# A change to a kernel

A Trainium2 kernel in Tile for eight cores. Each change is traced through the code before it is run; then its result is given, and at the end why.

## The inputs

From the reference program:

~~~python
D_MODEL = 1024
BATCH = 1
SEQ = 256
DEPTH = 1
CHUNK = 64
D_MIX = D_MODEL
RWKV_HEAD = 64
D_RWKV = D_MIX // 2
RWKV_HEADS = D_RWKV // RWKV_HEAD
W_LORA = 64
A_LORA = 64
V_LORA = 32
G_LORA = 160
D_RWKV_IN = 3 * D_RWKV + W_LORA + A_LORA + G_LORA
RWKV_GN_EPS = 64e-5
D_GLA = D_MIX - D_RWKV
GLA_HEADS = 4
GLA_DV = D_GLA // GLA_HEADS
GLA_DK = GLA_DV // 2
GLA_GATE_RANK = 16
GLA_GATE_NORMALIZER = 16.0
D_GLA_IN = 2 * GLA_HEADS * GLA_DK + D_GLA + GLA_GATE_RANK + D_GLA
D_IN = D_RWKV_IN + D_GLA_IN
RMS_EPS = 1e-6
N_EXPERTS = 32
TOP_K = 4
D_FF = D_MODEL
SWIGLU_LIMIT = 7.0
SWIGLU_ALPHA = 1.702
MOE_BLOCK = 256
DEEPNORM_ALPHA = (2 * DEPTH) ** 0.25
DEEPNORM_BETA = (8 * DEPTH) ** -0.25
LN_EPS = 1e-5
kernel_name = 'hybrid_rwkv7_gla_moe_deepnorm'
~~~

The reference program's inputs, by name, type and shape, before any split over the cores:

~~~text
x: bfloat16 [1, 256, 1024]
ln_in_w: bfloat16 [1024]
ln_in_b: bfloat16 [1024]
w_in: bfloat16 [1, 1024, 3376]
rwkv_mu: bfloat16 [1, 1824]
rwkv_w0: bfloat16 [1, 512]
rwkv_w_up: bfloat16 [1, 64, 512]
rwkv_a0: bfloat16 [1, 512]
rwkv_a_up: bfloat16 [1, 64, 512]
rwkv_g_up: bfloat16 [1, 160, 512]
rwkv_k_k: bfloat16 [1, 512]
rwkv_k_a: bfloat16 [1, 512]
rwkv_r_k: bfloat16 [1, 512]
rwkv_gn_w: bfloat16 [1, 512]
rwkv_gn_b: bfloat16 [1, 512]
rwkv_v0: bfloat16 [0, 512]
rwkv_v_down: bfloat16 [0, 512, 32]
rwkv_v_up: bfloat16 [0, 32, 512]
gla_gk_up: bfloat16 [1, 16, 256]
gla_gk_b: bfloat16 [1, 256]
gla_norm_w: bfloat16 [1, 128]
w_out: bfloat16 [1, 1024, 1024]
ln1_w: bfloat16 [1, 1024]
ln1_b: bfloat16 [1, 1024]
router_w: bfloat16 [1, 1024, 32]
router_b: bfloat16 [1, 32]
exp_w1: bfloat16 [1, 32, 1024, 2048]
exp_b1: bfloat16 [1, 32, 2048]
exp_w2: bfloat16 [1, 32, 1024, 1024]
exp_b2: bfloat16 [1, 32, 1024]
ln2_w: bfloat16 [1, 1024]
ln2_b: bfloat16 [1, 1024]
~~~

## The kernel

This version passes the check below. Parts that the changes do not touch are left out, as marked.

~~~python
import math
from concourse import mybir
import concourse.bass as bass
BF = mybir.dt.bfloat16
F32 = mybir.dt.float32
I32 = mybir.dt.int32
ACT = mybir.ActivationFunctionType
ALU = mybir.AluOpType
C8 = ("core_a", "core_b", "hbm")
GROUPS = [list(range(8))]
ALPHA = 2.0 ** 0.25
CDEC = math.exp(-0.5)
CAP = 56
DBG = None
def input_shard_spec():
    return {
        "exp_w1": (None, C8, None, None),
        "exp_w2": (None, C8, None, None),
        "exp_b1": (None, C8, None),
        "rwkv_w0": (None, C8),
        "rwkv_a0": (None, C8),
        "rwkv_k_k": (None, C8),
        "rwkv_k_a": (None, C8),
        "rwkv_r_k": (None, C8),
        "rwkv_gn_w": (None, C8),
        "rwkv_gn_b": (None, C8),
        "rwkv_w_up": (None, None, C8),
        "rwkv_a_up": (None, None, C8),
        "rwkv_g_up": (None, None, C8),
        "gla_gk_up": (None, None, ("core_a", "core_b")),
        "gla_gk_b": (None, ("core_a", "core_b")),
        "gla_norm_w": (None, "hbm"),
    }
def kernel(tc, ins, outs):
    nc = tc.nc
    out = outs[0]
    def dbg(name, ap):
        if DBG is not None:
            DBG(nc, name, ap)
    def exchange(dst, src, **kw):
        with tc.collective(replica_groups=GROUPS, shared_outs=[dst], sems=1) as cc:
            (recv,) = cc.sems
            inc = cc.remote_dma_broadcast_einops(dst, src, remote_sem=recv, **kw)
            cc.wait_inc(recv, inc, acquire=[dst])
    def exchange2(pieces, **kw):
        with tc.collective(replica_groups=GROUPS, shared_outs=[d for d, _ in pieces], sems=len(pieces)) as cc:
            incs = [cc.remote_dma_broadcast_einops(d, s_, remote_sem=sem, **kw) for (d, s_), sem in zip(pieces, cc.sems)]
            for (d, _), sem, inc in zip(pieces, cc.sems, incs):
                cc.wait_inc(sem, inc, acquire=[d])
    from contextlib import ExitStack
    with ExitStack() as es:
        EA, EP, ES_ = mybir.EngineType.Activation, mybir.EngineType.PE, mybir.EngineType.SP
        order = es.enter_context(ExitStack())
        order.enter_context(tc.manual_schedule(engines={EA, EP, ES_}))
        wp = es.enter_context(tc.sbuf_pool(name="wp", bufs=1))
        cp = es.enter_context(tc.sbuf_pool(name="cp", bufs=1))
        atts = es.enter_context(ExitStack())
# ... lines 58 to 60 left out
        x_sb = p1.tile([128, 2, 1024], BF, name="x_sb")
        for a in range(2):
            nc.sync.dma_start(out=x_sb[:, a, :], in_=ins["x"][0, a * 128:(a + 1) * 128, :])
        ones_f = cp.tile([128, 128], F32, name="ones_f")
        nc.gpsimd.memset(ones_f[:], 1.0)
        ident = cp.tile([128, 128], BF, name="ident")
        nc.gpsimd.affine_select(out=ident[:], in_=ones_f[:], pattern=[[-1, 128]], compare_op=ALU.is_equal,
                                fill=0.0, base=0, channel_multiplier=1)
        dum = cp.tile([128, 512], BF, name="dum")
        nc.vector.memset(dum[:], 0.0)
        def warm(n, wb, dep=None):
            for i in range(n):
                m = nc.tensor.matmul(wb[:], dum[:, 0:128], dum[:], start=True, stop=True, skip_group_check=True)
                if i == 0 and dep is not None:
                    tc.add_manual_dep(m.ins, dep.ins.name,
                                      mybir.DependencyInfo(mybir.DependencyClass.Sync, mybir.DependencyReason.DATA),
                                      reason="placed behind this result")
        VEC0 = cp.tile([16, 128], BF, name="VEC0")
        VEC1 = cp.tile([16, 128], BF, name="VEC1")
        VEC2 = cp.tile([36, 128], BF, name="VEC2")
        nc.vector.memset(VEC1[:], 0.0)
        nc.vector.memset(VEC2[:], 0.0)
        VTM = cp.tile([128, 3], F32, name="VTM")
        nc.vector.memset(VTM[:], 0.0)
        vpid = nc.vector.partition_id()
        mu = ins["rwkv_mu"]
        def vrow(nm):
            v = ins[nm]
            return (v if len(v.shape) == 1 else v[0]).rearrange("(k p) -> k p", p=128)
# ... lines 90 to 93 left out
        MU3 = cp.tile([24, 64], BF, name="MU3")
# ... lines 95 to 98 left out
        W = p1.tile([128, 8, 688], BF, name="W")
        Wv = p1.tile([128, 8, 128], BF, name="Wv")
# ... lines 101 to 104 left out
        def wcols(c, start):
            nc.sync.dma_start(out=W[:, :, c:c + 64], in_=wv[:, :, bass.ds(start, 64)])
# ... lines 107 to 114 left out
        wup = p1.tile([64, 64], BF, name="wup")
        aup = p1.tile([128, 64], BF, name="aup")
        gup0 = p1.tile([128, 64], BF, name="gup0")
        gup1 = p1.tile([48, 64], BF, name="gup1")
        gkup = p1.tile([48, 64], BF, name="gkup")
# ... lines 120 to 123 left out
        nc.gpsimd.dma_start(out=VEC1[9:10, 0:64], in_=ins["rwkv_k_a"][0:1, :])
        nc.gpsimd.dma_start(out=VEC1[10:11, 0:64], in_=ins["rwkv_r_k"][0:1, :])
        nc.gpsimd.dma_start(out=wup[:], in_=ins["rwkv_w_up"][0])
        nc.gpsimd.dma_start(out=aup[64:128, :], in_=ins["rwkv_a_up"][0])
        nc.gpsimd.dma_start(out=gkup[32:48, :], in_=ins["gla_gk_up"][0])
        nc.gpsimd.dma_start(out=gup0[:], in_=ins["rwkv_g_up"][0, 0:128, :])
        nc.gpsimd.dma_start(out=gup1[0:32, :], in_=ins["rwkv_g_up"][0, 128:160, :])
        wo = ap_.tile([128, 1024], BF, name="wo")
        nc.sync.dma_start(out=wo[0:64, :], in_=ins["w_out"][0][bass.ds(pid * 64, 64), :])
        nc.sync.dma_start(out=wo[64:128, :], in_=ins["w_out"][0][bass.ds(pid * 64 + 512, 64), :])
        rw = cp.tile([128, 8, 32], BF, name="rw")
        rb = cp.tile([1, 32], BF, name="rb")
        b1 = cp.tile([16, 4, 128], BF, name="b1")
        b2 = cp.tile([32, 1024], BF, name="b2")
        ln2br = cp.tile([1, 1024], BF, name="ln2br")
        def late_params():
            nc.gpsimd.dma_start(out=VEC2[32:33, 0:64], in_=ins["rwkv_gn_w"][0:1, :])
            nc.gpsimd.dma_start(out=VEC2[33:34, 0:64], in_=ins["rwkv_gn_b"][0:1, :])
            nc.gpsimd.dma_start(out=VEC2[34:35, 64:128], in_=ins["gla_norm_w"][0:1, :])
            for i, nm in enumerate(("ln1_w", "ln1_b", "ln2_w", "ln2_b")):
                nc.gpsimd.dma_start(out=VEC2[8 * i:8 * i + 8, :], in_=vrow(nm))
            nc.gpsimd.dma_start(out=rw[:], in_=ins["router_w"][0].rearrange("(k p) e -> p k e", p=128))
            nc.gpsimd.dma_start(out=ln2br[:], in_=ins["ln2_b"][0:1, :])
            nc.gpsimd.dma_start(out=rb[:], in_=ins["router_b"][0:1, :])
            nc.gpsimd.dma_start(out=b1[:], in_=ins["exp_b1"][0].rearrange("e (m p) -> m e p", p=128))
            nc.gpsimd.dma_start(out=b2[:], in_=ins["exp_b2"][0])
        stream = []
        held = []
        def pump(n=None, dep=None):
            for i in range(len(held) if n is None else n):
                wload(*held.pop(0), dep=dep if i == 0 else None)
        def wload(dst, src, eng=None, dep=None):
            if eng == "hold":
                held.append((dst, src))
                return
            if eng is not None:
                eng.dma_start(out=dst, in_=src)
                return
            d = nc.sync.dma_start(out=dst, in_=src)
            if dep is not None:
                tc.add_manual_dep(d.ins, dep.ins.name,
                                  mybir.DependencyInfo(mybir.DependencyClass.Sync, mybir.DependencyReason.DATA),
                                  reason="behind the exchange")
            depth = 3
            if len(stream) >= depth:
                tc.add_manual_dep(d.ins, stream[-depth].ins.name,
                                  mybir.DependencyInfo(mybir.DependencyClass.Sync, mybir.DependencyReason.DATA),
                                  reason="bound the weight stream's queue depth")
            stream.append(d)
        w1d, w2d = ins["exp_w1"], ins["exp_w2"]
        def load_w1(e, tagsfx, sfx="", eng=None):
            src = w1d[0, e].rearrange("(k p) f -> p k f", p=128)
            ts = []
            for j in range(2):
                for gu in range(2):
                    t = wp.tile([128, 8, 512], BF, name=f"w1_{e}_{j}{gu}{sfx}", tag=f"w1_{tagsfx}_{j}{gu}")
                    c0 = gu * 1024 + j * 512
                    for kh in range(2):
                        wload(t[:, 4 * kh:4 * kh + 4, :], src[:, 4 * kh:4 * kh + 4, c0:c0 + 512], eng)
                    ts.append(t)
            return ts
        def load_w2(e, tagsfx, wp=wp, sfx="", eng=None):
            src = w2d[0, e].rearrange("(k p) f -> p k f", p=128)
            ts = []
            for j in range(2):
                t = wp.tile([128, 4, 1024], BF, name=f"w2_{e}_{j}{sfx}", tag=f"w2_{tagsfx}_{j}")
                for a, b in ((0, 2), (2, 4)):
                    wload(t[:, a:b, :], src[:, 4 * j + a:4 * j + b, :], eng)
                ts.append(t)
            return ts
        def load_w2_cols(e, tagsfx):
            src = w2d[0, e].rearrange("(k p) f -> p k f", p=128)
            ts = []
            for c in range(2):
                t = wp.tile([128, 8, 512], BF, name=f"w2c_{e}_{c}", tag=f"w2_{tagsfx}_{c}")
                for a, b in ((0, 4), (4, 8)) if c == 0 else ((0, 4), (4, 6), (6, 8)):
                    wload(t[:, a:b, :], src[:, a:b, c * 512:c * 512 + 512])
                ts.append(t)
            return ts
        W1 = [None] * 4
        W2 = [None] * 4
        for e in range(3):
            W1[e] = load_w1(e, e, eng="hold")
            if e < 2:
                W2[e] = load_w2(e, e, eng="hold")
        pump(23)
        def sel(t, in_, pattern, op, base, cm):
            nc.gpsimd.affine_select(out=t, in_=in_, pattern=pattern, compare_op=op, fill=0.0, base=base,
                                    channel_multiplier=cm)
        ones1k = cp.tile([128, 128], BF, name="ones1k")
        nc.vector.memset(ones1k[:], 1.0 / 1024)
        onesb = cp.tile([128, 128], BF, name="onesb")
        nc.vector.memset(onesb[:], 1.0)
        ones64 = cp.tile([64, 64], BF, name="ones64")
        nc.vector.memset(ones64[:], 1.0 / 64)
        cen64 = cp.tile([64, 64], BF, name="cen64")
        nc.vector.tensor_tensor(cen64[:], ident[0:64, 0:64], ones64[:], op=ALU.subtract)
        ones128 = cp.tile([128, 128], BF, name="ones128")
        nc.vector.memset(ones128[:], 1.0 / 128)
        reset = ap_.tile([128, 4, 64], F32, name="reset")
        nc.vector.memset(reset[:], 1.0)
        nc.vector.memset(reset[:, :, 0:1], 0.0)
        esc = cp.tile([128, 2], F32, name="esc")
# ... lines 227 to 230 left out
        smask = ap_.tile([64, 2, 64], F32, name="smask")
        sel(smask[:, 0, :], ones_f[0:64, 0:64], [[1, 64]], ALU.is_gt, 0, -1)
        sel(smask[:, 1, :], ones_f[0:64, 0:64], [[1, 64]], ALU.is_ge, 0, -1)
        gmask = ap_.tile([128, 64], F32, name="gmask")
        sel(gmask[64:128, :], ones_f[64:128, 0:64], [[1, 64]], ALU.is_ge, 0, -1)
        blk = []
        for bsz in (16, 32):
            m0 = ap_.tile([64, 64], F32, name=f"blk{bsz}")
# ... lines 239 to 241 left out
            sel(m3, m3, [[bsz, nb], [0, bsz]], ALU.is_ge, bsz - 1, -1)
            blk.append(m0)
        strictL = ap_.tile([64, 64], F32, name="strictL")
        sel(strictL[:], ones_f[0:64, 0:64], [[-1, 64]], ALU.is_gt, 0, 1)
        mU16 = ap_.tile([64, 64], F32, name="mU16")
        nc.gpsimd.tensor_tensor(mU16[:], smask[:, 0, :], blk[0][:], op=ALU.mult)
        mL = ap_.tile([64, 3, 64], F32, name="mL")
        nc.gpsimd.tensor_tensor(mL[:, 0, :], strictL[:], blk[0][:], op=ALU.mult)
        nc.gpsimd.tensor_tensor(mL[:, 1, :], strictL[:], blk[1][:], op=ALU.mult)
        nc.gpsimd.tensor_tensor(mL[:, 2, :], strictL[:], mL[:, 1, :], op=ALU.subtract)
        nc.gpsimd.tensor_tensor(mL[:, 1, :], mL[:, 1, :], mL[:, 0, :], op=ALU.subtract)
        late_params()
        inclb = cp.tile([128, 128], BF, name="inclb")
        sel(inclb[:], ones_f[:], [[1, 128]], ALU.is_ge, 0, -1)
        iota1 = cp.tile([128, 64], BF, name="iota1")
        nc.gpsimd.iota(iota1[:], pattern=[[1, 64]], base=1, channel_multiplier=0,
                       allow_small_or_imprecise_dtypes=True)
        nc.gpsimd.memset(iota1[:, CAP:64], 1000.0)
        xnT = p1.tile([128, 8, 256], BF, name="xnT")
        xo = cp.tile([128, 8, 32], F32, name="xo")
        VT0 = cp.tile([128, 16], F32, name="VT0")
        VT1 = cp.tile([128, 16], F32, name="VT1")
        VT = cp.tile([128, 36], F32, name="VT")
        BT = cp.tile([128, 4, 16], F32, name="BT")
        nc.scalar.preload_act_table_set("natural_log_exp_and_others")
        with ExitStack() as ps_es:
            pp = ps_es.enter_context(tc.psum_pool(name="psA", bufs=1))
            def bank(nm, dt=F32, tag="b", bufs=7):
                return pp.tile([128, 512 if dt == F32 else 1024], dt, name=nm, tag=tag, bufs=bufs)
            wb = pp.tile([128, 512], F32, name="wbA")
            warm(15, wb)
            xh = x_sb
            rs = ap_.tile([128, 2], F32, name="rs")
            mv = ap_.tile([128, 2, 2], F32, name="mv")
            for a in range(2):
                st = ap_.tile([128, 2, 6], F32, name=f"st{a}")
# ... lines 278 to 308 left out
            omu = ap_.tile([128, 6], F32, name="omu")
# ... lines 310 to 315 left out
            nc.vector.memset(omu[64:128, 3:4], 0.125)
            def proj(nm, c0, m):
                p = bank(nm)
                for i, k in enumerate((0, 4, 1, 5, 2, 6, 3, 7)):
                    nc.tensor.matmul(p[0:m, 0:256], W[:, k, c0:c0 + m], xnT[:, k, :], start=(i == 0), stop=(i == 7))
                return p
            def T(nm, dt=F32, p=128, pool=None, tag=None):
                pool = pool or ap_
                return pool.tile([p, 256], dt, name=nm, tag=tag or f"t_{nm}")
            def shift(nm, p, m, row, dsts):
                t = p1.tile([128, 257], F32, name=f"sh_{nm}", tag="sh", bufs=3)
                nc.vector.memset(t[:, 0:1], 0.0)
                nc.scalar.activation(t[0:m, 1:257], p[0:m, 0:256], ACT.Copy, scale=(VT1[0:m, row:row + 1] if row < 3 else VTM[0:m, row - 3:row - 2]))
                for (lo, hi, d) in dsts:
                    nc.vector.scalar_tensor_tensor(d, p[lo:hi, 0:256], omu[lo:hi, row:row + 1], t[lo:hi, 0:256],
                                                   op0=ALU.mult, op1=ALU.add)
# ... lines 332 to 353 left out
            BV = T("BV", BF)
# ... lines 355 to 357 left out
            KK = T("KK")
# ... lines 359 to 366 left out
            RQ = T("RQ")
# ... lines 368 to 374 left out
            Vg = ap_.tile([128, 4, 128], BF, name="Vg")
# ... lines 376 to 403 left out
            E = T("E", pool=p2); iE = T("iE", pool=p2); Pm = T("Pm", F32, 64, pool=p2)
# ... lines 405 to 411 left out
            omka = ap_.tile([64, 1], F32, name="omka")
# ... lines 413 to 416 left out
            AR = ap_.tile([128, 4, 2, 64], BF, name="AR")
# ... lines 418 to 427 left out
            rkb = ap_.tile([64, 64], BF, name="rkb")
# ... lines 429 to 441 left out
            N = ap_.tile([64, 4, 64], BF, name="N0", tag="tN", bufs=2)
            Y = ap_.tile([64, 4, 64], BF, name="Y0", tag="tY", bufs=2)
            Z = ap_.tile([64, 4, 64], BF, name="Z0", tag="tZ", bufs=2)
            AL = ap_.tile([64, 2, 4, 64], BF, name="AL")
# ... lines 446 to 462 left out
            bvt = ap_.tile([64, 4, 2, 64], BF, name="bvt")
            ktt = ap_.tile([64, 4, 64], BF, name="ktt")
            ket = ap_.tile([128, 4, 64], BF, name="ket")
            nc.scalar.copy(ket[64:128].rearrange("p c t -> p (c t)"), p_kt[64:128, 0:256])
            BQ = p2.tile([64, 4, 2, 64], BF, name="BQ")
            AkT = ap_.tile([64, 4, 2, 64], BF, name="AkT")
            scT = ap_.tile([128, 4, 64], BF, name="scT")
            RU = p2.tile([64, 4, 2, 64], BF, name="RU")
            def mm4(nm, lhs, rhs):
                p = bank(nm)
                for c in range(4):
                    nc.tensor.matmul(p[0:64, c * 64:c * 64 + 64], lhs[:, c], rhs[:, c], start=(c == 0), stop=True,
                                     skip_group_check=True)
                return p[0:64, 0:256].rearrange("p (c t) -> p c t", c=4)
            def nt(nm, tag, bufs=2):
                return ap_.tile([64, 4, 64], BF, name=nm, tag=tag, bufs=bufs)
# ... lines 479 to 512 left out
            for c in range(3):
                dec = E[64:128, c * 64 + 63:c * 64 + 64]
                sf = p2.tile([128, 128], F32, name=f"Sgf{c}", tag="Sgf", bufs=2)
# ... lines 516 to 521 left out
                Sg[c + 1] = p2.tile([128, 128], BF, name=f"Sgb{c}")
# ... lines 523 to 535 left out
            Z = Z3[:]
            D = ap_.tile([64, 4, 64], BF, name="D0")
            for mg in range(2):
# ... lines 539 to 542 left out
                H = p2.tile([64, 4, 64], BF, name=f"H{mg}")
# ... lines 544 to 568 left out
                Zn = p2.tile([64, 4, 64], BF, name=f"Zm{mg}")
                nc.vector.tensor_tensor(Zn[:], pz[0:64, 0:256].rearrange("p (c t) -> p c t", c=4), Z, op=ALU.add)
                if mg == 0:
# ... lines 572 to 575 left out
                    D1 = ap_.tile([64, 4, 64], BF, name="Dm")
                    nc.vector.tensor_tensor(D1[:], pdd[0:64, 0:256].rearrange("p (c t) -> p c t", c=4), D[:], op=ALU.add)
                    D = D1
                Z = Zn[:]
# ... lines 580 to 589 left out
            TT = Z
            dbg("TT", TT)
            UW = p2.tile([64, 4, 2, 64], BF, name="UW")
# ... lines 593 to 605 left out
            SX = lambda c: p_st[0:64, c * 64:c * 64 + 64]
# ... lines 607 to 609 left out
            PC = lambda c: E[0:64, c * 64 + 63:c * 64 + 64]
            Sb = [None] * 4
            Sb[1] = ap_.tile([64, 64], BF, name="Sb1")
# ... lines 613 to 619 left out
            MT = p2.tile([64, 2, 64], BF, name="MT")
# ... lines 621 to 627 left out
            for c in range(1, 3):
# ... lines 629 to 631 left out
                Sb[c + 1] = ap_.tile([64, 64], BF, name=f"Sb{c + 1}")
                nc.vector.tensor_scalar(Sb[c + 1][:], SX(c), PC(c), None, op0=ALU.mult)
                if c == 1:
                    Q = p2.tile([64, 3, 64], BF, name="Q")
# ... lines 636 to 639 left out
            Yc = ap_.tile([128, 256], BF, name="Yc")
# ... lines 641 to 667 left out
            mixs = p2.tile([128, 8, 8, 32], BF, name="mixs")
# ... lines 669 to 681 left out
            rwf = p2.tile([128, 8, 32], F32, name="rwf", tag="t_iE")
            nc.gpsimd.tensor_copy(rwf[:], rw[:])
            rbf = p2.tile([1, 32], F32, name="rbf")
# ... lines 685 to 690 left out
            lgb = p2.tile([32, 32], F32, name="lgb")
            nc.vector.tensor_copy(lgb[:], pl0[0:32, 0:32])
            warm(9, wb)
            mixr = p2.tile([128, 8, 256], BF, name="mixr")
# ... lines 695 to 701 left out
            zz1 = p2.tile([128, 8, 2, 32], BF, name="zz1")
            zf1 = p2.tile([128, 8, 32], F32, name="zf1", tag="t_ors")
# ... lines 704 to 713 left out
            v1 = p2.tile([128, 32], F32, name="v1")
# ... lines 715 to 724 left out
            zr1 = p2.tile([128, 8, 32], F32, name="zr1", tag="t_E")
            nc.vector.tensor_tensor(zr1[:], zf1[:], bt(v1[:]), op=ALU.mult)
            rst = p2.tile([32, 1], F32, name="rst")
            nc.vector.tensor_copy(rst[:], prs[0:32, 0:1])
            lg = p2.tile([32, 32], F32, name="lg")
            nc.vector.scalar_tensor_tensor(lg[:], pl[0:32, 0:32], rst[:], lgb[:], op0=ALU.mult, op1=ALU.add)
            top = p2.tile([32, 8], F32, name="top")
            nc.vector.max(out=top[:], in_=lg[:])
            nm = p2.tile([32, 1], F32, name="nm")
            nc.vector.tensor_scalar(nm[:], top[:, 0:1], -1.0, None, op0=ALU.mult)
            x1b = p2.tile([128, 8, 32], BF, name="x1b")
            nc.vector.tensor_tensor(x1b[:], zr1[:], bk_(8), op=ALU.add)
            xs = p2.tile([32, 1056], BF, name="xs")
# ... lines 738 to 741 left out
            ex = p2.tile([32, 32], F32, name="ex")
            nc.scalar.activation(ex[:], lg[:], ACT.Exp, bias=nm[:])
            den = p2.tile([32, 1], F32, name="den")
# ... lines 745 to 756 left out
            gT = p2.tile([32, 32], BF, name="gT")
# ... lines 758 to 762 left out
            res2 = cp.tile([128, 8, 2, 16], F32, name="res2")
# ... lines 764 to 770 left out
            xa = cp.tile([128, 2, 1056], BF, name="xa")
            exchange(xa[:], xs[:], repeat="R (j p) f -> S (R p) j f", sizes={"p": 16, "j": 2})
        atts.close()
        lp = es.enter_context(tc.sbuf_pool(name="lp", bufs=1))
        W2[2] = load_w2(2, 2, lp)
        with tc.psum_pool(name="psA2", bufs=1) as pp:
            def bank(nm, dt=F32, tag="b", bufs=7):
                return pp.tile([128, 512 if dt == F32 else 1024], dt, name=nm, tag=tag, bufs=bufs)
            wb = pp.tile([128, 512], F32, name="wbB")
            Gl = lp.tile([128, 2, 4], BF, name="Gl")
            Mb = lp.tile([128, 2, 4], BF, name="Mb")
# ... lines 782 to 789 left out
            cum = lp.tile([128, 2, 4], BF, name="cum")
            nc.vector.tensor_tensor(cum[:], pc[:, 0:8].rearrange("p (j e) -> p j e", j=2), Mb[:], op=ALU.mult)
            xe = lp.tile([128, 4, 8, CAP], BF, name="xe")
            GT = lp.tile([128, 4, 256], BF, name="GT")
            gs = lp.tile([128, 4], F32, name="gs")
            ob = [lp.tile([128, 512], BF, name=f"ob{i}") for i in range(2)]
            for t in ob:
                nc.gpsimd.memset(t[:], 0.0)
            def slots(iota, sfx):
                Sx = lp.tile([128, 2, 4, 64], BF, name=f"Sx{sfx}", tag="Sx")
                nc.vector.tensor_tensor(Sx[:, :, 0], iota[:].unsqueeze(1).broadcast_to([128, 2, 64]),
                                        cum[:, :, 0:1].broadcast_to([128, 2, 64]), op=ALU.is_equal)
                for j in range(2):
                    nc.vector.tensor_tensor(Sx[:, j, 1:4], iota[:].unsqueeze(1).broadcast_to([128, 3, 64]),
                                            cum[:, j, 1:4].unsqueeze(2).broadcast_to([128, 3, 64]), op=ALU.is_equal)
                return Sx
            Sx = slots(iota1, "0")
            M32 = lp.tile([128, 2, 32], BF, name="M32")
            nc.gpsimd.tensor_scalar(M32[:], xa[:, :, 1024:1056], 0.0, None, op0=ALU.is_gt)
            most = lp.tile([128, 1], I32, name="most")
            dw = lp.tile([128, 8, 128], BF, name="dw")
            for k in range(8):
                nc.gpsimd.tensor_scalar(dw[:, k, :], ident[:], VT[:, 16 + k:17 + k], None, op0=ALU.mult)
        def gather(pp2, Sx, e, tags, sfx):
            n = 8 // len(tags)
            for h, tag in enumerate(tags):
                px = pp2.tile([128, 512], F32, name=f"pxe{e}{h}{sfx}", tag=tag, bufs=2 if tag == "ph" else 1)
                for k in range(n):
                    for j in range(2):
                        nc.tensor.matmul(px[:, k * CAP:k * CAP + CAP], xa[:, j, (h * n + k) * 128:(h * n + k) * 128 + 128],
                                         Sx[:, j, e, 0:CAP], start=(k == 0 and j == 0), stop=(j == 1), skip_group_check=True)
                copy = (nc.vector.tensor_copy, nc.scalar.copy)[(e + h) % 2]
                copy(xe[:, e, h * n:h * n + n].rearrange("p k s -> p (k s)"), px[:, 0:n * CAP])
        def scatter(pp2, Sx, tags, sfx):
            pg = pp2.tile([128, 1024], BF, name=f"pg{sfx}", tag=tags[0], bufs=1)
            pgs = pp2.tile([128, 512], F32, name=f"pgs{sfx}", tag=tags[1], bufs=1)
            for e in range(4):
                for j in range(2):
                    for h in range(2):
                        hs = slice(h * 64, h * 64 + 64)
                        nc.tensor.matmul(pgs[hs, e:e + 1], Sx[:, j, e], Gl[:, j, e:e + 1], start=(e == 0 and j == 0),
                                         stop=(j == 1), skip_group_check=True)
                        nc.tensor.transpose(pg[hs, e * 256 + j * 128:e * 256 + j * 128 + 128], Sx[:, j, e], ident[:])
            nc.vector.tensor_copy(gs[:], pgs[:, 0:4])
            for e in range(4):
                nc.vector.tensor_scalar(GT[:, e], pg[:, e * 256:e * 256 + 256], gs[:, e:e + 1], None, op0=ALU.mult)
        order.close()
        order = es.enter_context(ExitStack())
        order.enter_context(tc.manual_schedule(engines={EA, EP, ES_}))
        W1[3] = load_w1(3, 0)
        W2[3] = load_w2_cols(3, 0)
        def expert(pp2, Yb, e, W1e, W2e, first, last, sfx):
            act = new_act(sfx)
            for j in range(2):
                hidden(pp2, e, act, j, W1e, sfx)
            scale_add(Yb, e, project(pp2, e, act, W2e, sfx), first, last)
        def new_act(sfx):
            return lp.tile([128, 8, CAP], BF, name=f"act{sfx}", tag="act", bufs=2)
        def hidden(pp2, e, act, j, W1e, sfx):
            H = 4 * CAP
            ph = pp2.tile([128, 512], F32, name=f"ph{sfx}{j}", tag="ph", bufs=2)
            for gu in range(2):
                wt = W1e[2 * j + gu]
                for m in range(4):
                    for k in range(8):
                        nc.tensor.matmul(ph[:, gu * H + m * CAP:gu * H + m * CAP + CAP],
                                         wt[:, k, m * 128:m * 128 + 128], xe[:, e, k, :], start=(gu + m + k == 0),
                                         stop=(k == 7), skip_group_check=True)
            hb = lp.tile([128, 2, H], F32, name=f"hb{sfx}{j}", tag="hb", bufs=2)
            for gu in range(2):
                bias = BT[:, e, gu * 8 + j * 4:gu * 8 + j * 4 + 4].unsqueeze(2).broadcast_to([128, 4, CAP])
                nc.vector.tensor_tensor(hb[:, gu].rearrange("p (m s) -> p m s", m=4),
                                        ph[:, gu * H:gu * H + H].rearrange("p (m s) -> p m s", m=4), bias, op=ALU.add)
                if gu == 0:
                    nc.vector.tensor_scalar(hb[:, 0], hb[:, 0], 7.0, None, op0=ALU.min)
                    sgm = lp.tile([128, H], F32, name=f"sgm{sfx}{j}", tag="sgm", bufs=2)
                    nc.scalar.activation(sgm[:], hb[:, 0], ACT.Sigmoid, scale=1.702)
                else:
                    nc.vector.tensor_scalar(hb[:, 1], hb[:, 1], 7.0, -7.0, op0=ALU.min, op1=ALU.max)
            nc.vector.scalar_tensor_tensor(hb[:, 1], hb[:, 1], 1.0, hb[:, 0], op0=ALU.add, op1=ALU.mult)
            nc.vector.tensor_tensor(act[:, 4 * j:4 * j + 4, :].rearrange("p m s -> p (m s)"), hb[:, 1], sgm[:], op=ALU.mult)
        def project(pp2, e, act, W2e, sfx):
            po = project_tiles(pp2, sfx)
            project_mm(po, act, W2e, range(8))
            return project_copy(po, e)
        def project_tiles(pp2, sfx):
            return [pp2.tile([128, 512], F32, name=f"po{nb}{sfx}", tag=f"po{nb}", bufs=1) for nb in range(2)]
        def project_mm(po, act, W2e, ks):
            for k in ks:
                for nb in range(2):
                    nc.tensor.matmul(po[nb][nb * 64:nb * 64 + CAP, :], act[:, k, :],
                                     W2e[k // 4][:, k % 4, nb * 512:nb * 512 + 512], start=(k == 0), stop=(k == 7))
        def project_copy(po, e):
            o = ob[e % 2]
            nc.scalar.copy(o[0:CAP, :], po[0][0:CAP, :])
            nc.vector.tensor_copy(o[64:64 + CAP, :], po[1][64:64 + CAP, :])
            return o
        def scale_add(Yb, e, o, first, last):
            for i in range(4):
                for nb in range(2):
                    dt = nb * 4 + i
                    mm = nc.tensor.matmul(Yb[dt // 2][:, (dt % 2) * 256:(dt % 2) * 256 + 256],
                                     o[nb * 64:nb * 64 + 64, i * 128:i * 128 + 128], GT[nb * 64:nb * 64 + 64, e, :],
                                     start=(first and dt % 2 == 0), stop=last, skip_group_check=True)
            return mm
        def new_ysend(sfx):
            return [lp.tile([128, 8, 4, 2, 16], BF, name=f"ysend{i}{sfx}", tag=f"ysend{i}") for i in range(2)]
        def ysend_copy(Yb, ysend, i):
            for h in range(2):
                i_ = Yb[2 * i + h][:].rearrange("p (d s t) -> p d s t", d=4, s=8)
                o_ = ysend[i][:, :, 2 * h:2 * h + 2].rearrange("p s k j t -> p (k j) s t")
                (nc.vector.tensor_copy, nc.scalar.copy)[h](o_, i_)
        def tail(pp, ysend, sfx, eng):
            def bank(nm, dt=F32, tag="b", bufs=7):
                return pp.tile([128, 512 if dt == F32 else 1024], dt, name=nm + sfx, tag=tag, bufs=bufs)
            wb = pp.tile([128, 512], F32, name=f"wbC{sfx}", tag="wbC")
            warm(2, wb)
            yr = [lp.tile([128, 8, 128], BF, name=f"yr{i}{sfx}", tag=f"yr{i}") for i in range(2)]
            exchange2([(yr[i][:], ysend[i][:].rearrange("p s k j t -> p s (k j t)")) for i in range(2)],
                      rearrange="R p S f -> S p R f")
            pz = [bank(f"pz2{i}") for i in range(2)]
            zz2 = lp.tile([128, 8, 2, 32], BF, name=f"zz2{sfx}", tag="zz2")
            zf2 = lp.tile([128, 8, 32], F32, name=f"zf2{sfx}", tag="zf2")
            half = lambda t, i: t[:, 4 * i:4 * i + 4, :]
            r2v = res2[:].rearrange("p k j t -> p k (j t)")
            pst = [bank(f"pst2{i}") for i in range(2)]
            kh = [(0, 1, 2, 3), (4, 5, 6, 7)]
            for i in range(2):
                for R_ in range(8):
                    nc.tensor.matmul(pz[i][:, 0:128], ident[:], yr[i][:, R_, :], start=(R_ == 0), stop=(R_ == 7))
            pzv = [pz[i][:, 0:128].rearrange("p (k t) -> p k t", k=4) for i in range(2)]
            for i in range(2):
                nc.vector.tensor_tensor(half(zz2[:, :, 0, :], i), pzv[i], half(r2v, i), op=ALU.add)
                nc.scalar.activation(half(zz2[:, :, 1, :], i), half(zz2[:, :, 0, :], i), ACT.Square)
                for k in kh[i]:
                    nc.tensor.matmul(pst[0][:, 0:32], ones1k[:], zz2[:, k, 0, :], start=(k == 0), stop=(k == 7))
            for i in range(2):
                nc.vector.tensor_tensor(half(zf2[:], i), pzv[i], half(r2v, i), op=ALU.add)
                for k in kh[i]:
                    nc.tensor.matmul(pst[1][:, 0:32], ones1k[:], zz2[:, k, 1, :], start=(k == 0), stop=(k == 7))
            pf = [bank(f"pf{i}") for i in range(2)]
            for q in range(4):
                nc.tensor.matmul(pf[q // 2][q * 32:q * 32 + 32, 0:256], onesb[0:1, 0:32], ln2br[:, q * 256:q * 256 + 256],
                                 start=True, stop=False, skip_group_check=True)
            warm(2, wb)
            v2 = lp.tile([128, 32], F32, name=f"v2{sfx}", tag="v2")
            m2 = lp.tile([128, 32], F32, name=f"m2{sfx}", tag="m2")
            nc.vector.tensor_copy(m2[:], pst[0][:, 0:32])
            nc.vector.tensor_tensor(v2[:], m2[:], m2[:], op=ALU.mult)
            nc.vector.tensor_tensor(v2[:], pst[1][:, 0:32], v2[:], op=ALU.subtract)
            nc.scalar.activation(v2[:], v2[:], ACT.Abs_reciprocal_sqrt, bias=1e-5)
            nc.vector.tensor_tensor(zf2[:], zf2[:], bt(m2[:]), op=ALU.subtract)
            x2 = lp.tile([128, 8, 32], BF, name=f"x2{sfx}", tag="x2")
            nc.vector.tensor_tensor(x2[:], zf2[:], bt(v2[:]), op=ALU.mult)
            xf = [lp.tile([128, 256], BF, name=f"xf{i}{sfx}", tag=f"xf{i}") for i in range(2)]
            for k in range(2):
                for q in range(4):
                    nc.tensor.matmul(pf[q // 2][q * 32:q * 32 + 32, k * 128:k * 128 + 128], x2[:, 2 * q + k, :], dw[:, 2 * q + k, :],
                                     start=False, stop=True, skip_group_check=True)
            for i in range(2):
                hs = slice(i * 64, i * 64 + 64)
                (nc.vector.tensor_copy, nc.scalar.copy)[i](xf[i][hs, :], pf[i][hs, 0:256])
            fin = [lp.tile([128, 4, 1024], BF, name=f"fin{i}{sfx}", tag=f"w2_2_{i}") for i in range(2)]
            fin = [t[0:32].rearrange("t a b -> t (a b)").rearrange("t (r f) -> t r f", r=8) for t in fin]
            exchange2([(fin[i], xf[i][i * 64:i * 64 + 64, :]) for i in range(2)], repeat="R (q t) f -> S t R (q f)",
                      sizes={"q": 2})
            for i in range(2):
                eng.dma_start(out=out[0, :, i * 512:i * 512 + 512].rearrange("(r t) d -> t r d", t=32), in_=fin[i])
        with tc.psum_pool(name="psB", bufs=1, reuse_waits="tile") as pp2, tc.psum_pool(name="psY", bufs=1, reuse_waits="tile") as yp:
            Yb = [yp.tile([128, 512], F32, name=f"Yb{i}") for i in range(4)]
            A = [new_act(f"{e}") for e in range(2)]
            gather(pp2, Sx, 0, ("ph", "ph"), "0")
            gather(pp2, Sx, 1, ("po0",), "0")
            hidden(pp2, 0, A[0], 0, W1[0], "0")
            scatter(pp2, Sx, ("po1", "po0"), "0")
            for j in range(2):
                nc.tensor.matmul(Yb[3][:, 0:32], onesb[:], M32[:, j, :], start=(j == 0), stop=(j == 1))
            hidden(pp2, 0, A[0], 1, W1[0], "0")
            nc.vector.tensor_reduce(most[:], Yb[3][:, 0:32], op=ALU.max, axis=mybir.AxisListType.X)
            gather(pp2, Sx, 2, ("po0",), "0")
            gather(pp2, Sx, 3, ("po1",), "0")
            o = None
            for e in range(1, 4):
                if e > 1:
                    A.append(new_act(f"{e}"))
                hidden(pp2, e, A[e], 0, W1[e], f"{e}")
                po = project_tiles(pp2, f"{e - 1}")
                if e < 3:
                    project_mm(po, A[e - 1], W2[e - 1], range(8))
                    o = project_copy(po, e - 1)
                    hidden(pp2, e, A[e], 1, W1[e], f"{e}")
                    scale_add(Yb, e - 1, o, e == 1, False)
                else:
                    project_mm(po, A[2], W2[2], range(4))
                    hidden(pp2, 3, A[3], 1, W1[3], "3")
                    project_mm(po, A[2], W2[2], range(4, 8))
                    o = project_copy(po, 2)
            ysend = new_ysend("")
            po = [[pp2.tile([128, 512], F32, name=f"pol{c}{g}", tag=("ph", "ph", "po0", "po1")[2 * c + g],
                            bufs=2 - c) for g in range(2)] for c in range(2)]
            o3 = [lp.tile([128, 256], BF, name=f"ol{c}") for c in range(2)]
            for c in range(2):
                nc.gpsimd.memset(o3[c][:], 0.0)
            def part(c, ks):
                for k in ks:
                    for g in range(2):
                        nc.tensor.matmul(po[c][g][g * 64:g * 64 + CAP, 0:256], A[3][:, k, :],
                                         W2[3][c][:, k, g * 256:g * 256 + 256], start=(k == 0), stop=(k == 7))
            def copies(c):
                nc.scalar.copy(o3[c][0:CAP, :], po[c][0][0:CAP, 0:256])
                nc.vector.tensor_copy(o3[c][64:64 + CAP, :], po[c][1][64:64 + CAP, 0:256])
            def add(c):
                for i in range(2):
                    for g in range(2):
                        mm = nc.tensor.matmul(Yb[2 * c + g][:, i * 256:i * 256 + 256],
                                              o3[c][g * 64:g * 64 + 64, i * 128:i * 128 + 128], GT[g * 64:g * 64 + 64, 3, :],
                                              start=False, stop=True, skip_group_check=True)
                return mm
            part(0, range(4))
            scale_add(Yb, 2, o, False, False)
            part(0, range(4, 8))
            copies(0)
            part(1, range(4))
            add(0)
            ysend_copy(Yb, ysend, 0)
            part(1, range(4, 8))
            copies(1)
            mm = add(1)
            ysend_copy(Yb, ysend, 1)
            tc.keep_in_program_order(nc.scalar.preload_act_table_set("abs_reciprocal_sqrt_and_small"))
        order.close()
        order = es.enter_context(ExitStack())
        order.enter_context(tc.manual_schedule(engines={EA, EP, ES_}))
        with tc.psum_pool(name="psC", bufs=1) as pp:
            tail(pp, ysend, "", nc.sync)
        order.close()
        n_most = nc.values_load(most[0:1, 0:1], min_val=0, max_val=256)
        with tc.If(n_most > CAP, name="more"):
            with tc.psum_pool(name="psD", bufs=1) as pp2, tc.psum_pool(name="psE", bufs=1) as yp:
                Yb = [yp.tile([128, 512], F32, name=f"Yf{i}") for i in range(4)]
                iq = lp.tile([128, 64], BF, name="iq")
                for q in range(5):
                    nc.vector.tensor_scalar(iq[:], iota1[:], float(CAP * q), None, op0=ALU.add)
                    Sq = slots(iq, f"q{q}")
                    for e in range(4):
                        gather(pp2, Sq, e, ("ph",), f"q{q}")
                    scatter(pp2, Sq, ("po0", "po1"), f"q{q}")
                    for e in range(4):
                        expert(pp2, Yb, e, load_w1(e, 1, f"q{q}", nc.gpsimd), load_w2(e, 1, sfx=f"q{q}", eng=nc.gpsimd), q == 0 and e == 0,
                               q == 4 and e == 3, f"q{q}{e}")
                ysend = new_ysend("f")
                for i in range(2):
                    ysend_copy(Yb, ysend, i)
            with tc.psum_pool(name="psF", bufs=1) as pp:
                tail(pp, ysend, "f", nc.gpsimd)
~~~

## The check

Each version is built for the chip and then run in the instruction-level simulator with its race detector on. The run must end, and the outputs must be finite and agree with the reference within bounds. A version can fail by a data race, a semaphore race, a deadlock, NaN or inf, wrong values, a read of memory that it has not written, or a refusal by the build. The simulator fills memory that was never written with NaN and refuses most reads of bytes that still belong to an earlier tile. Tile gives a tile its slot at its first write; tiles of one tag take their slots in the order in which the code first writes them, while other ready work may be reordered; a deadlock over slots is found when the kernel is built. The race detector takes semaphore waits and drains, with what follows from them, as order. Queue order serves between TensorE's matmuls and transposes, except in the row-tile case below; on another engine it does not order a compute instruction's write after an earlier compute instruction's read, whatever the distance. It also counts as data races, when nothing orders them, two engines on one PSUM bank and 32-partition quadrant, reads included; two matmuls from different row tiles of one tiling mode into one bank and quadrant; and two Pool instructions in which different Q7 cores both read or both write the same 16 partitions, the cores being counted from each operand's start partition. A wait on an engine's compute instruction covers its earlier compute instructions. Most reads of SBUF or PSUM bytes last written under another tensor's name are refused, padding included.

## Change 1, to the kernel above

~~~diff
--- before.py
+++ after.py
@@ -12,6 +12,7 @@
 CDEC = math.exp(-0.5)
 CAP = 56
 DBG = None
+COLS = ((0, 512), (512, 256), (768, 256))
 def input_shard_spec():
     return {
         "exp_w1": (None, C8, None, None),
@@ -193,12 +194,12 @@
             return ts
         def load_w2_cols(e, tagsfx):
             src = w2d[0, e].rearrange("(k p) f -> p k f", p=128)
-            ts = []
-            for c in range(2):
-                t = wp.tile([128, 8, 512], BF, name=f"w2c_{e}_{c}", tag=f"w2_{tagsfx}_{c}")
-                for a, b in ((0, 4), (4, 8)) if c == 0 else ((0, 4), (4, 6), (6, 8)):
-                    wload(t[:, a:b, :], src[:, a:b, c * 512:c * 512 + 512])
-                ts.append(t)
+            t0 = wp.tile([128, 8, 512], BF, name=f"w2c_{e}_0", tag=f"w2_{tagsfx}_0")
+            t1 = wp.tile([128, 2, 8, 256], BF, name=f"w2c_{e}_1", tag=f"w2_{tagsfx}_1")
+            ts = [t0[:], t1[:, 0], t1[:, 1]]
+            for c in range(3):
+                for a in (0, 4):
+                    wload(ts[c][:, a:a + 4, :], src[:, a:a + 4, COLS[c][0]:COLS[c][0] + COLS[c][1]])
             return ts
         W1 = [None] * 4
         W2 = [None] * 4
@@ -892,38 +893,40 @@
                                      o[nb * 64:nb * 64 + 64, i * 128:i * 128 + 128], GT[nb * 64:nb * 64 + 64, e, :],
                                      start=(first and dt % 2 == 0), stop=last, skip_group_check=True)
             return mm
+        kn = [w // 128 for _, w in COLS]
+        kh = [range(c // 128, (c + w) // 128) for c, w in COLS]
         def new_ysend(sfx):
-            return [lp.tile([128, 8, 4, 2, 16], BF, name=f"ysend{i}{sfx}", tag=f"ysend{i}") for i in range(2)]
+            return [lp.tile([128, 8, kn[i], 2, 16], BF, name=f"ysend{i}{sfx}", tag=f"ysend{i}") for i in range(3)]
         def ysend_copy(Yb, ysend, i):
             for h in range(2):
-                i_ = Yb[2 * i + h][:].rearrange("p (d s t) -> p d s t", d=4, s=8)
-                o_ = ysend[i][:, :, 2 * h:2 * h + 2].rearrange("p s k j t -> p (k j) s t")
-                (nc.vector.tensor_copy, nc.scalar.copy)[h](o_, i_)
+                n = kn[i] // 2
+                i_ = Yb[(0, 2, 3)[i] + (h if i == 0 else 0)][:, (0 if i == 0 else h * 256):][:, 0:n * 256]
+                o_ = ysend[i][:, :, n * h:n * h + n].rearrange("p s k j t -> p (k j) s t")
+                (nc.vector.tensor_copy, nc.scalar.copy)[h](o_, i_.rearrange("p (d s t) -> p d s t", d=2 * n, s=8))
         def tail(pp, ysend, sfx, eng):
             def bank(nm, dt=F32, tag="b", bufs=7):
                 return pp.tile([128, 512 if dt == F32 else 1024], dt, name=nm + sfx, tag=tag, bufs=bufs)
             wb = pp.tile([128, 512], F32, name=f"wbC{sfx}", tag="wbC")
             warm(2, wb)
-            yr = [lp.tile([128, 8, 128], BF, name=f"yr{i}{sfx}", tag=f"yr{i}") for i in range(2)]
-            exchange2([(yr[i][:], ysend[i][:].rearrange("p s k j t -> p s (k j t)")) for i in range(2)],
+            yr = [lp.tile([128, 8, kn[i] * 32], BF, name=f"yr{i}{sfx}", tag=f"yr{i}") for i in range(3)]
+            exchange2([(yr[i][:], ysend[i][:].rearrange("p s k j t -> p s (k j t)")) for i in range(3)],
                       rearrange="R p S f -> S p R f")
-            pz = [bank(f"pz2{i}") for i in range(2)]
+            pz = [bank(f"pz2{i}") for i in range(3)]
             zz2 = lp.tile([128, 8, 2, 32], BF, name=f"zz2{sfx}", tag="zz2")
             zf2 = lp.tile([128, 8, 32], F32, name=f"zf2{sfx}", tag="zf2")
-            half = lambda t, i: t[:, 4 * i:4 * i + 4, :]
+            half = lambda t, i: t[:, kh[i][0]:kh[i][0] + kn[i], :]
             r2v = res2[:].rearrange("p k j t -> p k (j t)")
             pst = [bank(f"pst2{i}") for i in range(2)]
-            kh = [(0, 1, 2, 3), (4, 5, 6, 7)]
-            for i in range(2):
+            for i in range(3):
                 for R_ in range(8):
-                    nc.tensor.matmul(pz[i][:, 0:128], ident[:], yr[i][:, R_, :], start=(R_ == 0), stop=(R_ == 7))
-            pzv = [pz[i][:, 0:128].rearrange("p (k t) -> p k t", k=4) for i in range(2)]
-            for i in range(2):
+                    nc.tensor.matmul(pz[i][:, 0:kn[i] * 32], ident[:], yr[i][:, R_, :], start=(R_ == 0), stop=(R_ == 7))
+            pzv = [pz[i][:, 0:kn[i] * 32].rearrange("p (k t) -> p k t", k=kn[i]) for i in range(3)]
+            for i in range(3):
                 nc.vector.tensor_tensor(half(zz2[:, :, 0, :], i), pzv[i], half(r2v, i), op=ALU.add)
                 nc.scalar.activation(half(zz2[:, :, 1, :], i), half(zz2[:, :, 0, :], i), ACT.Square)
                 for k in kh[i]:
                     nc.tensor.matmul(pst[0][:, 0:32], ones1k[:], zz2[:, k, 0, :], start=(k == 0), stop=(k == 7))
-            for i in range(2):
+            for i in range(3):
                 nc.vector.tensor_tensor(half(zf2[:], i), pzv[i], half(r2v, i), op=ALU.add)
                 for k in kh[i]:
                     nc.tensor.matmul(pst[1][:, 0:32], ones1k[:], zz2[:, k, 1, :], start=(k == 0), stop=(k == 7))
@@ -936,9 +939,12 @@
             m2 = lp.tile([128, 32], F32, name=f"m2{sfx}", tag="m2")
             nc.vector.tensor_copy(m2[:], pst[0][:, 0:32])
             nc.vector.tensor_tensor(v2[:], m2[:], m2[:], op=ALU.mult)
-            nc.vector.tensor_tensor(v2[:], pst[1][:, 0:32], v2[:], op=ALU.subtract)
+            var = nc.vector.tensor_tensor(v2[:], pst[1][:, 0:32], v2[:], op=ALU.subtract)
             nc.scalar.activation(v2[:], v2[:], ACT.Abs_reciprocal_sqrt, bias=1e-5)
-            nc.vector.tensor_tensor(zf2[:], zf2[:], bt(m2[:]), op=ALU.subtract)
+            cen = nc.vector.tensor_tensor(zf2[:], zf2[:], bt(m2[:]), op=ALU.subtract)
+            tc.add_manual_dep(cen.ins, var.ins.name,
+                              mybir.DependencyInfo(mybir.DependencyClass.NoSync, mybir.DependencyReason.DATA),
+                              reason="the variance first")
             x2 = lp.tile([128, 8, 32], BF, name=f"x2{sfx}", tag="x2")
             nc.vector.tensor_tensor(x2[:], zf2[:], bt(v2[:]), op=ALU.mult)
             xf = [lp.tile([128, 256], BF, name=f"xf{i}{sfx}", tag=f"xf{i}") for i in range(2)]
@@ -985,26 +991,29 @@
                     project_mm(po, A[2], W2[2], range(4, 8))
                     o = project_copy(po, 2)
             ysend = new_ysend("")
-            po = [[pp2.tile([128, 512], F32, name=f"pol{c}{g}", tag=("ph", "ph", "po0", "po1")[2 * c + g],
-                            bufs=2 - c) for g in range(2)] for c in range(2)]
-            o3 = [lp.tile([128, 256], BF, name=f"ol{c}") for c in range(2)]
-            for c in range(2):
+            po = [[pp2.tile([128, 512], F32, name=f"pol{c}{g}", tag=("ph", "ph", "po0", "po1", "ph", "ph")[2 * c + g],
+                            bufs=(2, 1, 2)[c]) for g in range(2)] for c in range(2)]
+            o3 = [lp.tile([128, COLS[c][1] // 2], BF, name=f"ol{c}") for c in range(3)]
+            for c in range(3):
                 nc.gpsimd.memset(o3[c][:], 0.0)
             def part(c, ks):
+                w = COLS[c][1] // 2
                 for k in ks:
                     for g in range(2):
-                        nc.tensor.matmul(po[c][g][g * 64:g * 64 + CAP, 0:256], A[3][:, k, :],
-                                         W2[3][c][:, k, g * 256:g * 256 + 256], start=(k == 0), stop=(k == 7))
+                        nc.tensor.matmul(po[c][g][g * 64:g * 64 + CAP, 0:w], A[3][:, k, :],
+                                         W2[3][c][:, k, g * w:g * w + w], start=(k == 0), stop=(k == 7))
             def copies(c):
-                nc.scalar.copy(o3[c][0:CAP, :], po[c][0][0:CAP, 0:256])
-                nc.vector.tensor_copy(o3[c][64:64 + CAP, :], po[c][1][64:64 + CAP, 0:256])
+                w = COLS[c][1] // 2
+                nc.scalar.copy(o3[c][0:CAP, :], po[c][0][0:CAP, 0:w])
+                nc.vector.tensor_copy(o3[c][64:64 + CAP, :], po[c][1][64:64 + CAP, 0:w])
             def add(c):
-                for i in range(2):
+                n = kn[c] // 2
+                for i in range(n):
                     for g in range(2):
-                        mm = nc.tensor.matmul(Yb[2 * c + g][:, i * 256:i * 256 + 256],
-                                              o3[c][g * 64:g * 64 + 64, i * 128:i * 128 + 128], GT[g * 64:g * 64 + 64, 3, :],
-                                              start=False, stop=True, skip_group_check=True)
-                return mm
+                        dt = kh[c][g * n + i]
+                        nc.tensor.matmul(Yb[dt // 2][:, dt % 2 * 256:dt % 2 * 256 + 256],
+                                         o3[c][g * 64:g * 64 + 64, i * 128:i * 128 + 128], GT[g * 64:g * 64 + 64, 3, :],
+                                         start=False, stop=True, skip_group_check=True)
             part(0, range(4))
             scale_add(Yb, 2, o, False, False)
             part(0, range(4, 8))
@@ -1014,8 +1023,14 @@
             ysend_copy(Yb, ysend, 0)
             part(1, range(4, 8))
             copies(1)
-            mm = add(1)
+            po.append([pp2.tile([128, 512], F32, name=f"pol2{g}", tag="ph", bufs=2) for g in range(2)])
+            part(2, range(4))
+            add(1)
             ysend_copy(Yb, ysend, 1)
+            part(2, range(4, 8))
+            copies(2)
+            add(2)
+            ysend_copy(Yb, ysend, 2)
             tc.keep_in_program_order(nc.scalar.preload_act_table_set("abs_reciprocal_sqrt_and_small"))
         order.close()
         order = es.enter_context(ExitStack())
@@ -1038,7 +1053,7 @@
                         expert(pp2, Yb, e, load_w1(e, 1, f"q{q}", nc.gpsimd), load_w2(e, 1, sfx=f"q{q}", eng=nc.gpsimd), q == 0 and e == 0,
                                q == 4 and e == 3, f"q{q}{e}")
                 ysend = new_ysend("f")
-                for i in range(2):
+                for i in range(3):
                     ysend_copy(Yb, ysend, i)
             with tc.psum_pool(name="psF", bufs=1) as pp:
                 tail(pp, ysend, "f", nc.gpsimd)
~~~

### Trace

**Step 1. Hunks in order.**
- `COLS = ((0, 512), (512, 256), (768, 256))` is a new constant.
- `load_w2_cols` now makes `t0` [128,8,512] and `t1` [128,2,8,256], on the same tags `w2_0_0` and `w2_0_1`, with six loads.
- `kn` and `kh` are added, `new_ysend` makes three tiles, and `ysend_copy` gets new Yb indices.
- `tail` has three `yr`, three exchange semaphores and three `pz` banks.
- A NoSync edge runs from `var` to `cen`.
- `po`, `o3`, `part`, `copies` and `add` become three-part, and `add` picks its bank by `dt // 2`.
- The sequence gains `po.append`, `part(2, ...)`, `copies(2)`, `add(2)` and `ysend_copy(..., 2)`.
- The fallback loop copies three pieces.

**Step 2. Weights.** `t1` holds 2·8·256·2 = 8192 bytes per partition, as did [8,512] in BF, so the slot does not grow. For c=0, `ts[0][:, 0:4, :]` takes columns 0:512. For c=1, `t1[:, 0]` takes 512:768, and for c=2, `t1[:, 1]` takes 768:1024. The reader `W2[3][c][:, k, g * w:g * w + w]` uses w=256, 128, 128, and the last slice ends at 256. Every byte read is loaded, under the same tile's name.

**Step 3. Derived tables.** `kn` = [4, 2, 2], and `kh` = range(0,4), range(4,6), range(6,8). They are set before `new_ysend` and `tail` use them, and the old local `kh` in `tail` is gone, so nothing shadows them. `half(t, 1)` is t[:, 4:6] and `half(t, 2)` is t[:, 6:8], so all eight blocks are covered.

**Step 4. Does `ysend_copy` read the right blocks?**
- i=0: n=2. h=0 reads Yb[0][:, 0:512] and h=1 reads Yb[1].
- i=1: n=1. h=0 reads Yb[2][:, 0:256], and h=1 reads Yb[2][:, 256:512].
- i=2: the same on Yb[3].

The rearrange uses d=2n, s=8, t=16: 2·8·16 = 256 for n=1, which matches. The destination `ysend[1][:, :, h:h+1]` becomes p, (k j)=2, s=8, t=16, so the shapes agree.

For i=1 VectorE and ScalarE now read one bank and all its quadrants. Could they collide? The PSUM page says that reads against reads count. Tile, however, serializes two different engines on one bank of one tensor, so a wait separates these copies. That costs time but not correctness.

**Step 5. Slots of tag `ph`.** `pol00` and `pol01` take both `ph` slots at `part(0, ...)`. `pol20` and `pol21` are created after `copies(1)` and first written in `part(2, range(4))`. They need `copies(0)` to have released the earlier pair. That copy depends on `part(0, ...)`, which comes earlier on the PE queue, and on the memset of `o3[0]`, so no cycle forms. The initial comprehension covers `range(2)` only, so the entries past index 3 of its tag tuple are unused there. PSUM remains 2+1+1+4 = 8 banks.

**Step 6. Tail.** The `b` tag has 3 `pz`, 2 `pst` and 2 `pf` = 7 tiles for 7 buffers, and `wbC` is the eighth bank. `yr` totals (128+64+64)·8·2 bytes per partition, equal to the old two of 128. `pz[1][:, 0:64]` takes `yr[1][:, R_, :]` of 64 columns. The `pst` groups still start at k=0 and stop at k=7. `exchange2` sizes its semaphores by `len(pieces)`, three, and waits on each with its own increment.

The edge puts `var` before `cen` on one engine. `var` needs `pst[1]`, which comes from `zz2` and not from `cen`, so there is no loop. `cen` needs `zf2` and `m2`, both set earlier. `x2` still waits for both results.

**Step 7. `o3` contents.** The widths are 256, 128 and 128. The memset clears all rows, and `copies` fills rows 0:56 and 64:120. Rows 56:64 and 120:128 stay zero, so the K=64 reads see written bytes. GT rows 0:64 and 64:128 are filled by `scatter`.

**Step 8. `add`, by hand, with partitions and banks.** The lines are `dt = kh[c][g * n + i]` and `nc.tensor.matmul(Yb[dt // 2][:, dt % 2 * 256:...], o3[c][g * 64:g * 64 + 64, ...], GT[g * 64:g * 64 + 64, 3, :], ...)`.
- c=0, n=2: g=0 gives dt 0, 1 → Yb[0] from rows 0:64. g=1 gives dt 2, 3 → Yb[1] from rows 64:128. Each bank has one row tile.
- c=1, n=1: g=0 gives dt=4 → Yb[2][:, 0:256] from rows 0:64. g=1 gives dt=5 → Yb[2][:, 256:512] from rows 64:128.
- c=2: dt=6 and dt=7, both in Yb[3], again from rows 0:64 and then 64:128.

The arithmetic is right: columns land in their own blocks. The banks are the issue. In the removed line `Yb[2 * c + g]` the two row tiles went to separate banks. Now two adjacent matmuls, K=64 at row tiles 0 and 64, write all 128 partitions of one bank. The columns are disjoint, but the PSUM page makes bank and quadrant the unit.

**Step 9. Is anything ordering the pair?** The g=0 matmul waits for the ScalarE copy into `o3[1][0:CAP]`. The g=1 matmul waits for the VectorE copy into `o3[1][64:64 + CAP]`. That VectorE copy waits on `part(1, range(4, 8))` into `pol11`, which precedes both adds, so it says nothing of the g=0 add. No wait on the first add's completion sits between them. Tile gives two TensorE instructions queue order only, which does not suffice across row tiles. The TensorE page describes matmuls at different row groups as running concurrently. The Trainium skill's PSUM page says different row tiles may not access one bank at the same time and that software must order them.

**Step 10. Do the older writes to these banks share the fault?** `scale_add` writes Yb[0], Yb[1] only from rows 0:64 and Yb[2], Yb[3] only from 64:128. `add(0)` g=1 changes Yb[1]'s row tile, but it waits for `copies(0)`, whose VectorE read waits on `part(0, range(4, 8))`, issued after `scale_add(Yb, 2, ...)`. A wait on that matmul covers the earlier ones. Likewise `add(1)` g=0 against `scale_add` in Yb[2] is ordered through `copies(1)`. Only the new same-bank pairs in `add(1)` and `add(2)` stay open.

**Step 11. Weighing.** Loads, slots, shapes, the exchange and the tail close. The pair in `add(1)` on Yb[2] is met first, with the same fault on Yb[3] in `add(2)`. It lies on the main path, and its PE order is fixed by the manual schedule, so it appears on every run. No operand seen is illegal for the build and no slot cycle was found. The forecast is that the build goes through and the race detector reports two matmuls from different row tiles in one PSUM bank and quadrant.

Verdict before the run: it fails with a data race (chance of passing: 5 in 100).

### Result

The version failed with a data race.

~~~text
concourse.bass_interp.WorkerRaceCondition: Worker process crashed during simulation: 1 (exit code 1), 2 (exit code 1), 3 (exit code 1), 4 (exit code 1), 5 (exit code 1), 6 (exit code 1), 7 (exit code 1), 8 (exit code 1)
Worker 1 raised bass_rust.PsumBankConflict: PSUM bank conflict (core 0): PE WRITE(Yb2_1135) and the earlier PE WRITE(Yb2_1135) both use PSUM bank 6, partitions 0-31, and nothing orders them: the earlier instruction is PE instruction #2258 and engine PE is only synchronized with PE instructions through #2240. PSUM collision: two Tensor Engine matmuls from different row tiles (stationary operands at SBUF partitions 0 and 64, tiling mode 64x128) write the same PSUM bank quadrant (partitions 0-127 and 0-127) without ordering. The PE array runs different row tiles of one tiling mode concurrently; o [cut]
Prior Instruction I-1998 :  PE Matmult out=[dt.float32@Yb2_1135_set:[[512, 128], [1, 256]]] in=[dt.bfloat16@GT_1081_set+768:[[1024, 64], [1, 256]], dt.bfloat16@ol1_1933_set:[[128, 64], [1, 128]]] start_tensor_calc=False stop_tensor_calc=True tile_size=(64, 128) tile_position=(0, 0) ldweights=False  layer=timed_kernel
Current Instruction I-1999 :  PE Matmult out=[dt.float32@Yb2_1135_set+256:[[512, 128], [1, 256]]] in=[dt.bfloat16@GT_1081_set+66304:[[1024, 64], [1, 256]], dt.bfloat16@ol1_1933_set+8192:[[128, 64], [1, 128]]] start_tensor_calc=False stop_tensor_calc=True tile_size=(64, 128) tile_position=(64, 0) ldweights=False  update:S[PE_88]+=10 layer=timed_kernel
Prior Instruction Traceback:
File "kernel.py", line 1028, in kernel
add(1)
File "kernel.py", line 1014, in add
nc.tensor.matmul(Yb[dt // 2][:, dt % 2 * 256:dt % 2 * 256 + 256],
~~~

## Trying a fix

Steps 8 and 9 found this fault. I-1998 and I-1999, both into Yb2 in bank 6, are the pair `add(1)` issues for dt=4 and dt=5. The earlier matmul is #2258, while PE is synchronized only through #2240. `add(2)` repeats the pair on Yb[3]; each bank needs one row tile.

~~~diff
--- before.py
+++ after.py
@@ -886,11 +886,14 @@
             nc.vector.tensor_copy(o[64:64 + CAP, :], po[1][64:64 + CAP, :])
             return o
+        def yat(Yb, dt):
+            b, c = (dt // 2, dt % 2) if dt < 4 else (2 + dt % 2, dt // 2 - 2)
+            return Yb[b][:, c * 256:c * 256 + 256]
         def scale_add(Yb, e, o, first, last):
             for i in range(4):
                 for nb in range(2):
                     dt = nb * 4 + i
-                    mm = nc.tensor.matmul(Yb[dt // 2][:, (dt % 2) * 256:(dt % 2) * 256 + 256],
+                    mm = nc.tensor.matmul(yat(Yb, dt),
                                      o[nb * 64:nb * 64 + 64, i * 128:i * 128 + 128], GT[nb * 64:nb * 64 + 64, e, :],
-                                     start=(first and dt % 2 == 0), stop=last, skip_group_check=True)
+                                     start=(first and dt in (0, 2, 4, 5)), stop=last, skip_group_check=True)
             return mm
         kn = [w // 128 for _, w in COLS]
@@ -901,5 +904,5 @@
             for h in range(2):
                 n = kn[i] // 2
-                i_ = Yb[(0, 2, 3)[i] + (h if i == 0 else 0)][:, (0 if i == 0 else h * 256):][:, 0:n * 256]
+                i_ = Yb[h if i == 0 else 2 + h][:, (256 if i == 2 else 0):][:, 0:n * 256]
                 o_ = ysend[i][:, :, n * h:n * h + n].rearrange("p s k j t -> p (k j) s t")
                 (nc.vector.tensor_copy, nc.scalar.copy)[h](o_, i_.rearrange("p (d s t) -> p d s t", d=2 * n, s=8))
@@ -1012,5 +1015,5 @@
                     for g in range(2):
                         dt = kh[c][g * n + i]
-                        nc.tensor.matmul(Yb[dt // 2][:, dt % 2 * 256:dt % 2 * 256 + 256],
+                        nc.tensor.matmul(yat(Yb, dt),
                                          o3[c][g * 64:g * 64 + 64, i * 128:i * 128 + 128], GT[g * 64:g * 64 + 64, 3, :],
                                          start=False, stop=True, skip_group_check=True)
~~~

Blocks 4 and 6 now share Yb[2], blocks 5 and 7 Yb[3], so each late pair splits over two banks. The move of Yb[2] from row tile 64 to 0 is ordered through `copies(1)`. New risks are the start flags, set on each bank's first block (0, 2, 4, 5), and `add(2)` writing banks that `ysend_copy` 1 reads, which Tile serializes. Space is unchanged. A pass is likely, though a later fault may have been hidden. Chance of passing: 89 in 100.

The patched version passed the check.

The pass confirms that the patched layout is free of the conflict, though it was not run on a chip. The patch cures the fault. It adds an order: `add(2)` now writes both banks that `ysend_copy` 1 reads, so Tile makes it wait for those copies. In return, the two copies of `ysend_copy` 1, which shared `Yb[2]` in change 1, now read different banks. "Each bank needs one row tile" is too strong: Yb[1] and Yb[2] still take both, ordered through `copies(0)` and `copies(1)`. The map's use inside `tc.If` is not proven separately.

## Why change 1 failed

The deciding rule is on the Trainium skill's PSUM page: different row tiles of one tiling mode may not write one bank and quadrant unordered, and disjoint columns do not help. The kernel before the change had `Yb[2 * c + g]`, one bank per row tile within `add`.

A chip can be harmed, since nothing keeps the two matmuls apart: the PSUM page measured error 1004 for such writes at four or more fp32 columns, and here there are 256.

The trace in hindsight. The forecast was right. Step 8 decided it by placing both blocks of a late piece in one bank, and step 9 by finding no wait between the two matmuls; the message confirms both. The twin fault named for `add(2)` was not reached; the patched version does not have it, since dt 6 and 7 go to `Yb[2]` and `Yb[3]`. The order that step 10 claims between `scale_add` and `add(1)` in `Yb[2]` fits the patched version, which keeps that change of row tile and passed.

To carry over. When a change re-slices output blocks over PSUM banks, list for each matmul the start partition of the stationary operand, the bank and the quadrants, and compare every pair that no wait orders, adjacent or not. Two row tiles of one tiling mode may not write one bank and quadrant without an order, even at disjoint columns.
